# First RMS norm of the next token block moved into the last layer's FFN, with private staging views for the final norm

A Trainium2 kernel in raw Bass for eight cores, reviewed for correctness before it was run.

## The reference

~~~python
import jax, jax.numpy as jnp
from jax import lax
import numpy as np
D_MODEL = 1024
BATCH = 16
SEQ = 4096
DEPTH = 4
N_MIXERS = 3
N_CONV_LAYERS = (DEPTH + 2) // 3
N_SG_LAYERS = (DEPTH + 1) // 3
N_MLA_LAYERS = DEPTH // 3
CONV_WIDTH = 31
SG_CHUNK = 128
SG_GROUPS = 8
SG_DIM = D_MODEL
SG_GROUP_DIM = SG_DIM // SG_GROUPS
MLA_HEADS = 8
MLA_NOPE_DIM = 128
MLA_ROPE_DIM = 64
MLA_V_DIM = 128
MLA_QK_DIM = MLA_NOPE_DIM + MLA_ROPE_DIM
MLA_Q_RANK = 384
MLA_KV_RANK = 256
MLA_DOWN_DIM = MLA_Q_RANK + MLA_KV_RANK + MLA_ROPE_DIM
ROPE_THETA = 10000.0
ATTN_BLOCK = 128
D_FF = 4 * D_MODEL
EPS = 1e-6
kernel_name = "interleaved_conv_gmlp_mla_trunk"
def rms_norm(x, g):
    xf = x.astype(jnp.float32)
    y = xf * lax.rsqrt(jnp.mean(xf * xf, axis=-1, keepdims=True) + EPS)
    return (y * g.astype(jnp.float32)).astype(x.dtype)
def layer_norm(x, g, b):
    xf = x.astype(jnp.float32)
    mu = jnp.mean(xf, axis=-1, keepdims=True)
    xc = xf - mu
    y = xc * lax.rsqrt(jnp.mean(xc * xc, axis=-1, keepdims=True) + EPS)
    return (y * g.astype(jnp.float32) + b.astype(jnp.float32)).astype(x.dtype)
def conformer_conv(h, w_in, b_in, dw, dw_b, ln_g, ln_b, w_out, b_out):
    z = h @ w_in + b_in
    a, gate = jnp.split(z, 2, axis=-1)
    z = a * jax.nn.sigmoid(gate)
    z = lax.conv_general_dilated(
        z, dw[:, None, :], window_strides=(1,), padding=[(CONV_WIDTH - 1, 0)],
        dimension_numbers=("NWC", "WIO", "NWC"), feature_group_count=D_MODEL) + dw_b
    z = jax.nn.silu(layer_norm(z, ln_g, ln_b))
    return z @ w_out + b_out
def spatial_gating(h, w_in, b_in, ln_g, ln_b, w_s, b_s, w_out, b_out):
    B, S, _ = h.shape
    z = jax.nn.gelu(h @ w_in + b_in, approximate=False)
    u, v = jnp.split(z, 2, axis=-1)
    v = layer_norm(v, ln_g, ln_b)
    v = v.reshape(B, S // SG_CHUNK, SG_CHUNK, SG_GROUPS, SG_GROUP_DIM)
    mask = jnp.tril(jnp.ones((SG_CHUNK, SG_CHUNK), dtype=bool))
    w = jnp.where(mask[None], w_s, jnp.zeros((), w_s.dtype))
    s = jnp.einsum('gts,bnsgc->bntgc', w, v) + b_s.T[:, :, None]
    return (u * s.reshape(B, S, SG_DIM)) @ w_out + b_out
def rope_angles(positions):
    inv_freq = ROPE_THETA ** (-(jnp.arange(0, MLA_ROPE_DIM, 2, dtype=jnp.float32) / MLA_ROPE_DIM))
    ang = positions.astype(jnp.float32)[..., None] * inv_freq
    return jnp.cos(ang), jnp.sin(ang)
def apply_rope(x, cos, sin):
    xf = x.astype(jnp.float32)
    x1, x2 = jnp.split(xf, 2, axis=-1)
    return jnp.concatenate([x1 * cos - x2 * sin, x2 * cos + x1 * sin], axis=-1).astype(x.dtype)
def causal_block_attention(q, k, v):
    B, S, H, Dq = q.shape
    nb = S // ATTN_BLOCK
    qb = q.reshape(B, nb, ATTN_BLOCK, H, Dq).transpose(1, 0, 2, 3, 4)
    k_pos = jnp.arange(S)
    scale = MLA_QK_DIM ** -0.5
    def one_block(args):
        q_blk, i = args
        s = jnp.einsum('bqhd,bkhd->bhqk', q_blk, k, preferred_element_type=jnp.float32) * scale
        q_pos = i * ATTN_BLOCK + jnp.arange(ATTN_BLOCK)
        s = jnp.where(k_pos[None, :] <= q_pos[:, None], s, -jnp.inf)
        p = jax.nn.softmax(s, axis=-1).astype(v.dtype)
        return jnp.einsum('bhqk,bkhd->bqhd', p, v)
    o = lax.map(one_block, (qb, jnp.arange(nb)))
    return o.transpose(1, 0, 2, 3, 4).reshape(B, S, H, MLA_V_DIM)
def mla(h, positions, w_down, q_norm, kv_norm, w_uq, w_ukv, w_out):
    B, S, _ = h.shape
    lat = h @ w_down
    q_lat, kv_lat, k_rope = jnp.split(lat, [MLA_Q_RANK, MLA_Q_RANK + MLA_KV_RANK], axis=-1)
    q = (rms_norm(q_lat, q_norm) @ w_uq).reshape(B, S, MLA_HEADS, MLA_QK_DIM)
    kv = (rms_norm(kv_lat, kv_norm) @ w_ukv).reshape(B, S, MLA_HEADS, MLA_NOPE_DIM + MLA_V_DIM)
    q_nope, q_rope = jnp.split(q, [MLA_NOPE_DIM], axis=-1)
    k_nope, v = jnp.split(kv, [MLA_NOPE_DIM], axis=-1)
    cos, sin = rope_angles(positions)
    q_rope = apply_rope(q_rope, cos[:, :, None, :], sin[:, :, None, :])
    k_rope = apply_rope(k_rope, cos, sin)
    q = jnp.concatenate([q_nope, q_rope], axis=-1)
    k = jnp.concatenate([k_nope, jnp.broadcast_to(k_rope[:, :, None, :], (B, S, MLA_HEADS, MLA_ROPE_DIM))], axis=-1)
    o = causal_block_attention(q, k, v)
    return o.reshape(B, S, MLA_HEADS * MLA_V_DIM) @ w_out
def squared_relu_mlp(h, w_up, w_down):
    return jnp.square(jax.nn.relu(h @ w_up)) @ w_down
def setup_inputs(seed: int = 0) -> dict:
    key = jax.random.key(seed)
    ks = jax.random.split(key, 32)
    f32 = jnp.float32
    res = (2.0 * DEPTH) ** -0.5
    def nrm(k, shape, scale):
        return jax.random.normal(k, shape, f32) * scale
    def gain(k, shape):
        return 1.0 + 0.05 * jax.random.normal(k, shape, f32)
    x = jax.random.normal(ks[0], (BATCH, SEQ, D_MODEL), f32)
    offset = jax.random.randint(ks[1], (BATCH, 1), 0, 1024, dtype=jnp.int32)
    positions = offset + jnp.arange(SEQ, dtype=jnp.int32)[None, :]
    nc, ns, nm = N_CONV_LAYERS, N_SG_LAYERS, N_MLA_LAYERS
    return {
        "x": x,
        "positions": positions,
        "mix_norm": gain(ks[2], (DEPTH, D_MODEL)),
        "conv_w_in": nrm(ks[3], (nc, D_MODEL, 2 * D_MODEL), D_MODEL ** -0.5),
        "conv_b_in": nrm(ks[4], (nc, 2 * D_MODEL), 0.02),
        "conv_dw": nrm(ks[5], (nc, CONV_WIDTH, D_MODEL), CONV_WIDTH ** -0.5),
        "conv_dw_b": nrm(ks[6], (nc, D_MODEL), 0.02),
        "conv_ln_g": gain(ks[7], (nc, D_MODEL)),
        "conv_ln_b": nrm(ks[8], (nc, D_MODEL), 0.02),
        "conv_w_out": nrm(ks[9], (nc, D_MODEL, D_MODEL), D_MODEL ** -0.5 * res),
        "conv_b_out": nrm(ks[10], (nc, D_MODEL), 0.02),
        "sg_w_in": nrm(ks[11], (ns, D_MODEL, 2 * SG_DIM), D_MODEL ** -0.5),
        "sg_b_in": nrm(ks[12], (ns, 2 * SG_DIM), 0.02),
        "sg_ln_g": gain(ks[13], (ns, SG_DIM)),
        "sg_ln_b": nrm(ks[14], (ns, SG_DIM), 0.02),
        "sg_w_spatial": nrm(ks[15], (ns, SG_GROUPS, SG_CHUNK, SG_CHUNK), SG_CHUNK ** -0.5),
        "sg_b_spatial": 1.0 + nrm(ks[16], (ns, SG_GROUPS, SG_CHUNK), 0.1),
        "sg_w_out": nrm(ks[17], (ns, SG_DIM, D_MODEL), SG_DIM ** -0.5 * res),
        "sg_b_out": nrm(ks[18], (ns, D_MODEL), 0.02),
        "mla_w_down": nrm(ks[19], (nm, D_MODEL, MLA_DOWN_DIM), D_MODEL ** -0.5),
        "mla_q_norm": gain(ks[20], (nm, MLA_Q_RANK)),
        "mla_kv_norm": gain(ks[21], (nm, MLA_KV_RANK)),
        "mla_w_uq": nrm(ks[22], (nm, MLA_Q_RANK, MLA_HEADS * MLA_QK_DIM), MLA_Q_RANK ** -0.5),
        "mla_w_ukv": nrm(ks[23], (nm, MLA_KV_RANK, MLA_HEADS * (MLA_NOPE_DIM + MLA_V_DIM)), MLA_KV_RANK ** -0.5),
        "mla_w_out": nrm(ks[24], (nm, MLA_HEADS * MLA_V_DIM, D_MODEL), (MLA_HEADS * MLA_V_DIM) ** -0.5 * res),
        "ffn_norm": gain(ks[25], (DEPTH, D_MODEL)),
        "ffn_w_up": nrm(ks[26], (DEPTH, D_MODEL, D_FF), D_MODEL ** -0.5),
        "ffn_w_down": nrm(ks[27], (DEPTH, D_FF, D_MODEL), D_FF ** -0.5 * res),
        "final_norm": gain(ks[28], (D_MODEL,)),
    }
def reference(x, positions, mix_norm, conv_w_in, conv_b_in, conv_dw, conv_dw_b, conv_ln_g, conv_ln_b,
              conv_w_out, conv_b_out, sg_w_in, sg_b_in, sg_ln_g, sg_ln_b, sg_w_spatial, sg_b_spatial,
              sg_w_out, sg_b_out, mla_w_down, mla_q_norm, mla_kv_norm, mla_w_uq, mla_w_ukv, mla_w_out,
              ffn_norm, ffn_w_up, ffn_w_down, final_norm):
    for i in range(DEPTH):
        kind, j = i % N_MIXERS, i // N_MIXERS
        h = rms_norm(x, mix_norm[i])
        if kind == 0:
            y = conformer_conv(h, conv_w_in[j], conv_b_in[j], conv_dw[j], conv_dw_b[j],
                               conv_ln_g[j], conv_ln_b[j], conv_w_out[j], conv_b_out[j])
        elif kind == 1:
            y = spatial_gating(h, sg_w_in[j], sg_b_in[j], sg_ln_g[j], sg_ln_b[j],
                               sg_w_spatial[j], sg_b_spatial[j], sg_w_out[j], sg_b_out[j])
        else:
            y = mla(h, positions, mla_w_down[j], mla_q_norm[j], mla_kv_norm[j],
                    mla_w_uq[j], mla_w_ukv[j], mla_w_out[j])
        x = x + y
        x = x + squared_relu_mlp(rms_norm(x, ffn_norm[i]), ffn_w_up[i], ffn_w_down[i])
    return rms_norm(x, final_norm)
~~~

## The kernel before

This version passed the check below.

Parts that the change does not touch are left out, as marked.

~~~python
import math
import numpy as np
import concourse.bass as bass
import concourse.mybir as mybir
from concourse.bass_utils import run_bass_kernel_spmd
F32 = mybir.dt.float32
BF16 = mybir.dt.bfloat16
I32 = mybir.dt.int32
AF = mybir.ActivationFunctionType
ALU = mybir.AluOpType
D = 1024
DFF = 4096
EPS = 1e-6
CW = 31
TB = 512
NCORES = 8
V_MIX, V_FFN, V_FIN, V_CONV, V_SG, V_MLA, V_ROPE, NVEC = 0, 32, 64, 72, 216, 248, 253, 256
class LT:
    __slots__ = ("name", "last_w", "readers", "pend")
    def __init__(self, name):
        self.name = name
        self.last_w = []
        self.readers = {}
        self.pend = None
class Eng:
    def __init__(self, name, eng, sem, inorder_self=False):
        self.name = name
        self.eng = eng
# ... lines 29 to 41 left out
class FW:
    def __init__(self, nc):
        self.nc = nc
        self.pe = Eng("pe", nc.tensor, nc.alloc_semaphore("sem_pe"), inorder_self=True)
        self.act = Eng("act", nc.scalar, nc.alloc_semaphore("sem_act"))
        self.dve = Eng("dve", nc.vector, nc.alloc_semaphore("sem_dve"))
        self.pool = Eng("pool", nc.gpsimd, nc.alloc_semaphore("sem_pool"))
        self.sp = Eng("sp", nc.sync, nc.alloc_semaphore("sem_sp"))
        self.q_sp = DmaQ(self.sp, [nc.alloc_semaphore(f"dsp{i}") for i in range(12)])
        self.q_pool = DmaQ(self.pool, [nc.alloc_semaphore(f"dpl{i}") for i in range(12)])
        self.q_act = DmaQ(self.act, [nc.alloc_semaphore(f"dac{i}") for i in range(6)])
    def _waits(self, E, reads, writes, extra=None, append=False):
        need = {}
        def req(ev):
# ... lines 56 to 76 left out
        for k, (s, v) in need.items():
            if E.seen.get(k, 0) < v:
                E.eng.wait_ge(s, v)
                E.seen[k] = v
                E.nwait += 1
    def op(self, E, fn, reads=(), writes=(), signal=True, app=False):
        self._waits(E, reads, writes, append=app)
        ins = fn()
        E.nins += 1
# ... lines 86 to 106 left out
    def dma(self, Q, out_ap, in_ap, reads=(), writes=(), append=False, **kw):
        E = Q.E
# ... lines 109 to 111 left out
        extra = (sem, 16 * cnt) if cnt > 0 else None
        self._waits(E, reads, writes, extra, append=append)
        E.eng.dma_start(out=out_ap, in_=in_ap, **kw).then_inc(sem, 16)
        E.nins += 1
# ... lines 116 to 127 left out
GB = 1024
# ... lines 129 to 140 left out
class Arena:
    def __init__(self, nc, name, nbytes):
        self.n = nbytes
        self.tt = nc.alloc_sbuf_tensor(name, [128, nbytes // 2], BF16)
        self.lts = [LT(f"{name}.{i}") for i in range((nbytes + GB - 1) // GB)]
    def view(self, off, shape, dt, dims=None):
        esz = 2 if dt == BF16 else 4
        n = 1
        for d_ in shape[1:]:
            n *= d_
        assert off % GB == 0 and off + n * esz <= self.n, (off, n * esz, self.n)
        ap = self.tt[0:shape[0], off // 2:(off + n * esz) // 2]
        if esz == 4:
            ap = ap.bitcast(dt)
        if len(shape) == 3:
            ap = ap.rearrange("p (a b) -> p a b", a=shape[1])
        elif len(shape) == 4:
            ap = ap.rearrange("p (a b c) -> p a b c", a=shape[1], b=shape[2])
        return V(ap, self.lts[off // GB:(off + n * esz + GB - 1) // GB], esz)
class One:
    def __init__(self, t, name):
# ... lines 162 to 166 left out
class Task:
    def __init__(self, gen):
        self.gen = gen
        self.done = False
UNIT = 16384
RING = {"conv": (0, 1, 2), "sg": (0, 1, 2), "mla": (0, 1, 2), "ffn": (0, 1, 2, 3, 4)}
class WMan:
    def __init__(self, stages):
# ... lines 175 to 178 left out
        self.k = 0
        self.ready = []
    def pump(self):
        while self.k < len(self.todo):
            n, fn = self.todo[self.k]
            ok = set(range(5))
            for m in range(max(self.cur, 0), n + 1):
                ok &= set(RING[self.stages[m][0]])
            pick = [u for u in self.free if u in ok]
            if not pick:
                return
            u = pick[0]
            self.free.remove(u)
            self.ready.append((u, fn(u)))
            self.k += 1
    def enter(self):
        self.cur += 1
        self.pump()
    def get(self):
        self.pump()
        h = self.ready.pop(0)
        if h[1].keep is not None:
            h[1].keep()
        return h
    def release(self, h):
        self.free.append(h[0])
        self.pump()
def build_program(S, NSEQ, layer_kinds):
    assert S % TB == 0 and NSEQ == 2
    NBT = S // TB
    nc = bass.Bass("TRN2", target_bir_lowering=False)
    try:
        nc.allow_low_precision("bf16 matmul operands with fp32 accumulation")
# ... lines 212 to 218 left out
    PE, ACT, DVE, POOL, SP = fw.pe, fw.act, fw.dve, fw.pool, fw.sp
    nL = len(layer_kinds)
    def din(name, shape, dt=F32):
        return nc.dram_tensor(name, list(shape), dt, kind="ExternalInput").ap()
    def dscr(name, shape, dt):
        return nc.dram_tensor(name, list(shape), dt, kind="Internal").ap()
    x_d = din("x", [NSEQ, D, S])
    pos_d = din("pos", [NSEQ, S], I32)
    vecs_d = din("vecs", [128, NVEC])
    wup_d = din("ffn_w_up", [4, D, DFF])
    wdn_d = din("ffn_w_down", [4, DFF, D])
# ... lines 230 to 241 left out
    y_d = nc.dram_tensor("y", [NSEQ, D, S], F32, kind="ExternalOutput").ap()
# ... lines 243 to 247 left out
    sb_scr = dscr("sb_scr", [128, 1024], F32)
    kT_lt = [[LT(f"kT{s}.{c}") for c in range(NBT)] for s in range(NSEQ)]
    v_lt = [[LT(f"v{s}.{c}") for c in range(NBT)] for s in range(NSEQ)]
    kr_lt = [[LT(f"kr{s}.{c}") for c in range(NBT)] for s in range(NSEQ)]
    dg_lt = [[LT(f"dg{l}.{g}") for g in range(16)] for l in range(2)]
    ws_lt = [LT("ws")]
    sb_lt = [LT("sb")]
    NU = 7
    UN = Arena(nc, "unit", NU * UNIT)
    MISC = Arena(nc, "misc", 16384)
    KRA = Arena(nc, "krb", 8192)
    lbx = Arena(nc, "lbx", 2048).view(0, [128, 2, TB], BF16)
    Xt = nc.alloc_sbuf_tensor("xt", [128, 2, 8, TB], F32)
    Xl = [[LT(f"x{s}.{c}") for c in range(8)] for s in range(2)]
    Ht = nc.alloc_sbuf_tensor("ht", [128, 2, 8, TB], BF16)
    Hl = [[LT(f"h{s}.{c}") for c in range(8)] for s in range(2)]
    NT = 6
    Tb = [One(nc.alloc_sbuf_tensor(f"tmp{i}", [128, TB], F32), f"tmp{i}") for i in range(NT)]
    AR = [One(nc.alloc_sbuf_tensor(f"rms{s}", [128, TB], F32), f"rms{s}") for s in range(2)]
    ZH = [[One(nc.alloc_sbuf_tensor(f"zh{l}_{s}", [128, 16, 16], BF16), f"zh{l}_{s}") for s in range(2)] for l in range(2)]
    st = nc.alloc_sbuf_tensor("st", [128, 64], F32)
    st_l = [[LT("st0")], [LT("st1")]]
    vecs = One(nc.alloc_sbuf_tensor("vecs_sb", [128, NVEC], F32), "vecs")
    ones = One(nc.alloc_sbuf_tensor("ones", [128, 128], BF16), "ones")
    ob = One(nc.alloc_sbuf_tensor("ob", [128, 128], BF16), "ob")
    tri = One(nc.alloc_sbuf_tensor("tri", [128, 128], BF16), "tri")
    i2 = One(nc.alloc_sbuf_tensor("i2", [128, 64], BF16), "i2")
    cst = One(nc.alloc_sbuf_tensor("cst", [128, 4], F32), "cst")
    def X(s, c):
        return Xt[:, s, c, :]
    def H(s, c):
        return Ht[:, s, c, :]
    def vcol(k):
        return vecs.t[:, k:k + 1]
    ps_t = nc.alloc_psum_tensor("ps", [128, 4096], F32)
    psb = [One(ps_t[:, i * 512:(i + 1) * 512], f"ps{i}") for i in range(8)]
    ps_k = [0]
    t_k = [0]
    def psum():
        b = psb[ps_k[0] % 6]
        ps_k[0] += 1
        return b
    def tmp():
        b = Tb[t_k[0] % NT]
        t_k[0] += 1
        return b
    bg = []
    def spawn(gen):
        t = Task(gen)
        bg.append(t)
        return t
    def tick():
        for t in list(bg):
            if t.done:
                continue
            try:
                next(t.gen)
            except StopIteration:
                t.done = True
                bg.remove(t)
    def finish(t):
        while not t.done:
            tick()
    def later(fn):
        def g():
            yield
            fn()
        spawn(g())
    def mm(p_ap, p, lhsT, rhs, start, stop, reads, signal):
        fw.op(PE, lambda: nc.tensor.matmul(p_ap, lhsT=lhsT, rhs=rhs, start=start, stop=stop),
              reads=reads, writes=p.all, signal=signal)
    def act(out, in_, func, reads, writes, app=False, **kw):
        fw.op(ACT, lambda: nc.scalar.activation(out=out, in_=in_, func=func, **kw), reads=reads, writes=writes, app=app)
    def tt(out, a, b, op, reads, writes):
        fw.op(DVE, lambda: nc.vector.tensor_tensor(out=out, in0=a, in1=b, op=op), reads=reads, writes=writes)
    def ts(out, a, s1, s2, op0, op1, reads, writes):
        kw = {} if op1 is None else {"op1": op1}
        fw.op(DVE, lambda: nc.vector.tensor_scalar(out=out, in0=a, scalar1=s1, scalar2=s2, op0=op0, **kw),
              reads=reads, writes=writes)
    def stt(out, a, sc, b, op0, op1, reads, writes, app=False):
        fw.op(DVE, lambda: nc.vector.scalar_tensor_tensor(out=out, in0=a, scalar=sc, in1=b, op0=op0, op1=op1),
              reads=reads, writes=writes, app=app)
    def vcopy(out, in_, reads, writes):
        fw.op(DVE, lambda: nc.vector.tensor_copy(out=out, in_=in_), reads=reads, writes=writes)
    idf = tmp()
    idb = tmp()
    idv = idf.t[:, 0:128]
    idbv = idb.t[:].bitcast(BF16)[:, 0:128]
    fw.op(POOL, lambda: nc.gpsimd.memset(idv, 0.0), writes=idf.all)
    fw.op(POOL, lambda: nc.gpsimd.affine_select(out=idv, in_=idv, pattern=[[-1, 128]], compare_op=ALU.not_equal,
                                                fill=1.0, base=0, channel_multiplier=1), reads=idf.all, writes=idf.all)
    tt(i2.t[:], idv[:, 0:64], idv[:, 64:128], ALU.add, idf.all, i2.all)
    fw.op(DVE, lambda: nc.vector.memset(ones.t[:], 1.0), writes=ones.all)
    fw.op(DVE, lambda: nc.vector.memset(ob.t[:], 0.0), writes=ob.all)
    fw.op(DVE, lambda: nc.vector.memset(ob.t[0:64, 0:64], 1.0), writes=ob.all)
    fw.op(DVE, lambda: nc.vector.memset(ob.t[64:128, 64:128], 1.0), writes=ob.all)
    fw.op(DVE, lambda: nc.vector.memset(cst.t[:, 0:1], EPS), writes=cst.all)
    idf2 = tmp()
    idv2 = idf2.t[:, 0:128]
    fw.op(POOL, lambda: nc.gpsimd.memset(idv2, 1.0), writes=idf2.all)
    fw.op(POOL, lambda: nc.gpsimd.affine_select(out=idv2, in_=idv2, pattern=[[1, 128]], compare_op=ALU.is_ge,
                                                fill=0.0, base=0, channel_multiplier=-1), reads=idf2.all, writes=idf2.all)
    vcopy(tri.t[:], idv2, idf2.all, tri.all)
    fw.dma(fw.q_sp, vecs.t[:], vecs_d, writes=vecs.all)
    def unit(u):
        return UN.view(u * UNIT, [128, UNIT // 2], BF16)
# ... lines 354 to 359 left out
    def w_mla_d(u):
        v = UN.view(u * UNIT, [128, 8, 768], BF16)
        src = mwd_d.rearrange("(k p) n -> p k n", p=128)
        fw.dma(fw.q_pool, v.t[:, :, 0:704], src, writes=v.all)
        fw.dma(fw.q_pool, v.t[:, :, 704:736], src[:, :, 672:704], writes=v.all, append=True)
        fw.dma(fw.q_pool, v.t[:, :, 736:768], src[:, :, 640:672], writes=v.all, append=True)
        return v
    def w_mla_q(u):
        v = UN.view(u * UNIT, [128, 3, 8, 256], BF16)
        src = mwq_d.rearrange("(k p) (h e) -> p k h e", p=128, e=192)
        for k in range(3):
            fw.dma(fw.q_pool, v.t[:, k, :, 0:192], src[:, k], writes=v.all, append=(k > 0))
            fw.dma(fw.q_pool, v.t[:, k, :, 192:224], src[:, k, :, 160:192], writes=v.all, append=True)
            fw.dma(fw.q_pool, v.t[:, k, :, 224:256], src[:, k, :, 128:160], writes=v.all, append=True)
        return v
    def w_mla_kv(u):
        v = UN.view(u * UNIT, [128, 2, 2, 1024], BF16)
        src = mwkv_d.rearrange("(k p) (h w e) -> p k w h e", p=128, w=2, e=128)
        for k in range(2):
            for w in range(2):
                fw.dma(fw.q_pool, v.t[:, k, w, :].rearrange("p (h e) -> p h e", h=8), src[:, k, w],
                       writes=v.all, append=(k + w > 0))
        return v
    wc_scr = {}
    def cached(key, bt, fn, shape):
        n_ = 1
        for d_ in shape[1:]:
            n_ *= d_
        if key not in wc_scr:
            wc_scr[key] = (dscr(f"wc_{key}", [128, n_], BF16), [LT(f"wc_{key}")])
        scr, lt = wc_scr[key]
        def f(u):
            if bt == 0:
                v = fn(u)
                v.keep = lambda: fw.dma(fw.q_sp, scr, UN.view(u * UNIT, [128, n_], BF16).t, reads=v.all, writes=lt)
            else:
                v = UN.view(u * UNIT, shape, BF16)
                fw.dma(fw.q_pool, UN.view(u * UNIT, [128, n_], BF16).t, scr, reads=lt, writes=v.all)
            return v
        return f
    def stage_loads(li, bt):
        kind = layer_kinds[li]
        F8 = [128, 8, 1024]
        if kind == "conv":
            cj = li // 3
            m = [(f"ci{cj}a", w_full(cwin_d[cj][:, 0:1024]), F8), (f"ci{cj}g", w_full(cwin_d[cj][:, 1024:2048]), F8),
                 (f"co{cj}", w_full(cwout_d[cj]), F8)]
        elif kind == "sg":
            m = [("siu", w_full(swin_d[0][:, 0:1024]), F8), ("siv", w_full(swin_d[0][:, 1024:2048]), F8),
                 ("so", w_full(swout_d[0]), F8)]
        else:
            m = [("md", w_mla_d, [128, 8, 768]), ("mq", w_mla_q, [128, 3, 8, 256]), ("mkv", w_mla_kv, [128, 2, 2, 1024]),
                 ("mo", w_full(mwo_d), F8)]
        up = [(f"up{li}_{q}", w_full(wup_d[li][:, q * 1024:(q + 1) * 1024]), F8) for q in range(4)]
        dn = [(f"dn{li}_{q}", w_full(wdn_d[li][q * 1024:(q + 1) * 1024, :]), F8) for q in range(4)]
        f = [up[0], up[1], dn[0], dn[1], up[2], up[3], dn[2], dn[3]]
        return [(kind, [cached(k_, bt, fn, sh) for k_, fn, sh in m]), ("ffn", [cached(k_, bt, fn, sh) for k_, fn, sh in f])]
    WM = WMan([sg_ for bt in range(NBT) for li in range(nL) for sg_ in stage_loads(li, bt)])
    out_evs = []
    def sqacc(s, c):
        if c == 0:
            act(AR[s].t[:], X(s, c), AF.Square, [Xl[s][c]], AR[s].all)
        else:
            t = tmp()
            act(t.t[:], X(s, c), AF.Square, [Xl[s][c]], t.all)
            later(lambda: tt(AR[s].t[:], AR[s].t[:], t.t[:], ALU.add, AR[s].all + t.all, AR[s].all))
    def resid(s, oc, p, bias, last):
        if bias is None:
            tt(X(s, oc), p.t[:], X(s, oc), ALU.add, p.all + [Xl[s][oc]], [Xl[s][oc]])
        else:
            stt(X(s, oc), p.t[:], vcol(bias + oc), X(s, oc), ALU.add, ALU.add,
                p.all + [Xl[s][oc]] + vecs.all, [Xl[s][oc]])
        if last:
            sqacc(s, oc)
    def norm_task(s, gk, done=None):
        yield
        yield
        hi, lo = H(s, 0), H(s, 1)
        vcopy(hi, AR[s].t[:], AR[s].all, [Hl[s][0]])
        tt(lo, AR[s].t[:], hi, ALU.subtract, AR[s].all + [Hl[s][0]], [Hl[s][1]])
        yield
        yield
        p = psum()
        mm(p.t[:], p, ones.t[:], hi, True, False, ones.all + [Hl[s][0]], False)
        mm(p.t[:], p, ones.t[:], lo, False, True, ones.all + [Hl[s][1]], True)
        act(AR[s].t[:], p.t[:], AF.Ln, p.all + cst.all, AR[s].all, scale=1.0 / D, bias=cst.t[:, 0:1])
        act(AR[s].t[:], AR[s].t[:], AF.Exp, AR[s].all, AR[s].all, scale=-0.5)
        yield
        for c in range(8):
            if done is None:
                stt(H(s, c), X(s, c), vcol(gk + c), AR[s].t[:], ALU.mult, ALU.mult,
                    [Xl[s][c]] + AR[s].all + vecs.all, [Hl[s][c]])
            else:
                stt(X(s, c), X(s, c), vcol(gk + c), AR[s].t[:], ALU.mult, ALU.mult,
                    [Xl[s][c]] + AR[s].all + vecs.all, [Xl[s][c]])
                done(c)
            if c % 2 == 1:
                yield
    def load_x(s, bt):
        for c in range(8):
            fw.dma(fw.q_sp, X(s, c), x_d[s, c * 128:(c + 1) * 128, bt * TB:(bt + 1) * TB], writes=[Xl[s][c]])
    def first_norm(s):
        for c in range(8):
            sqacc(s, c)
            yield
        yield from norm_task(s, V_MIX)
    def last_norm(s, bt):
        def store(c):
            out_evs.append(fw.dma(fw.q_sp, y_d[s, c * 128:(c + 1) * 128, bt * TB:(bt + 1) * TB], X(s, c),
                                  reads=[Xl[s][c]]))
        yield from norm_task(s, V_FIN, store)
        if bt + 1 < NBT:
            load_x(s, bt + 1)
            yield
            yield from first_norm(s)
    nt = [None, None]
    def next_norm(s, li, bt):
        if li < nL:
            nt[s] = spawn(norm_task(s, V_MIX + 8 * li))
        else:
            nt[s] = spawn(last_norm(s, bt))
    def proj(s, wo, bias, li, hook=None):
        for oc in range(8):
            p = psum()
            for k in range(8):
                mm(p.t[:], p, wo[1].t[:, k, oc * 128:(oc + 1) * 128], H(s, k), k == 0, k == 7,
                   wo[1].part(k * 1024, 1024) + [Hl[s][k]], k == 7)
            resid(s, oc, p, bias, True)
            if hook is not None:
                hook(oc)
            tick()
        nt[s] = spawn(norm_task(s, V_FFN + 8 * li))
    def ffn(li, bt):
        WM.enter()
        aT = [UN.view((5 + s) * UNIT, [128, 16, TB], BF16) for s in range(2)]
        for h in range(2):
            for q in range(2):
                wu = WM.get()
                for s in range(2):
                    if h == 0 and q == 0:
                        finish(nt[s])
                    for fc in range(8):
                        p = psum()
                        for k in range(8):
                            mm(p.t[:], p, wu[1].t[:, k, fc * 128:(fc + 1) * 128], H(s, k), k == 0, k == 7,
                               wu[1].part(k * 1024, 1024) + [Hl[s][k]], k == 7)
                        t = tmp()
                        o = q * 8 + fc
                        al = aT[s].part(o * TB, TB)
                        act(t.t[:], p.t[:], AF.Relu, p.all, t.all)
                        if fc % 2 == 0:
                            tt(aT[s].t[:, o, :], t.t[:], t.t[:], ALU.mult, t.all, al)
                        else:
                            act(aT[s].t[:, o, :], t.t[:], AF.Square, t.all, al)
                        tick()
                WM.release(wu)
            wd = [WM.get(), WM.get()]
            for s in range(2):
                for oc in range(8):
                    p = psum()
                    for k in range(16):
                        w = wd[k // 8][1]
                        mm(p.t[:], p, w.t[:, k % 8, oc * 128:(oc + 1) * 128], aT[s].t[:, k, :], k == 0, k == 15,
                           w.part((k % 8) * 1024, 1024) + aT[s].part(k * TB, TB), k == 15)
                    resid(s, oc, p, None, h == 1)
                    tick()
                if h == 1:
                    next_norm(s, li + 1, bt)
            WM.release(wd[0])
            WM.release(wd[1])
    def conv(li, bt):
        cj = li // 3
        cv = V_CONV + 72 * cj
        WM.enter()
        wa, wg = WM.get(), WM.get()
        NW2 = 8
        W2 = [UN.view(3 * UNIT + i * 4096, [128, 32, 64], BF16) for i in range(NW2)]
        cT = UN.view(5 * UNIT, [128, 8, TB], F32)
        G = UN.view(6 * UNIT, [128, 16, 272], BF16)
        cbr = [MISC.view(i * GB, [128, TB], BF16) for i in range(3)]
        c2r = [MISC.view((3 + i) * GB, [128, TB], BF16) for i in range(3)]
        wv = MISC.view(6 * GB, [128, 512], F32)
        if bt == 0:
            fw.dma(fw.q_sp, wv.t, cdw_d[cj], writes=wv.all)
        seq = [(s, g) for s in range(2) for g in range(16)]
        fk = [0]
        def fill():
            if fk[0] >= len(seq):
                return
            s, g = seq[fk[0]]
            w2 = W2[fk[0] % NW2]
            fk[0] += 1
            flat = w2.t.rearrange("p a b -> p (a b)")
            if bt == 0 and s == 0:
                tt(w2.t, i2.t[:].unsqueeze(1).to_broadcast([128, 32, 64]),
                   wv.t[:, g * 32:(g + 1) * 32].unsqueeze(2).to_broadcast([128, 32, 64]), ALU.mult,
                   i2.all + wv.all, w2.all)
                fw.dma(fw.q_sp, dg_scr[cj, g], flat, reads=w2.all, writes=[dg_lt[cj][g]])
            else:
                fw.dma(fw.q_sp, flat, dg_scr[cj, g], reads=[dg_lt[cj][g]], writes=w2.all)
        for _ in range(NW2):
            fill()
        uk = [0]
        def ln_task(s, p1, p2):
            yield
            m, r = tmp(), tmp()
            mv, rv = m.t[:, 0:256], r.t[:, 0:256]
            ts(mv, p1.t[:, 0:256], 1.0 / D, None, ALU.mult, None, p1.all, m.all)
            tt(rv, mv, mv, ALU.mult, m.all, r.all)
            stt(rv, p2.t[:, 0:256], 1.0 / D, rv, ALU.mult, ALU.subtract, p2.all + r.all, r.all)
            a = AR[s]
            mr, rs = a.t[:, 0:256], a.t[:, 256:512]
            act(rs, rv, AF.Ln, r.all + cst.all, a.all, bias=cst.t[:, 0:1])
            act(rs, rs, AF.Exp, a.all, a.all, scale=-0.5)
            tt(mr, mv, rs, ALU.mult, m.all + a.all, a.all)
            yield
            for oc in range(8):
                c3 = cT.t[:, oc, :].rearrange("p (i u) -> p i u", i=2)
                cl = cT.part(oc * TB, TB)
                tt(c3, c3, rs.unsqueeze(1).to_broadcast([128, 2, 256]), ALU.mult, cl + a.all, cl)
                tt(c3, c3, mr.unsqueeze(1).to_broadcast([128, 2, 256]), ALU.subtract, cl + a.all, cl)
                for i in range(2):
                    g = 2 * oc + i
                    for po in range(2):
                        pr = slice(64 * po, 64 * po + 64)
                        ov = Ht[64 * i:64 * i + 64, s, oc, :].rearrange("p (u two) -> p two u", two=2)[:, po, :]
                        act(ov, cT.t[pr, oc, i * 256:(i + 1) * 256], AF.Silu, cl + vecs.all, [Hl[s][oc]], app=i + po > 0,
                            scale=vecs.t[pr, cv + 32 + g:cv + 33 + g], bias=vecs.t[pr, cv + 48 + g:cv + 49 + g])
                yield
        lnt = [None, None]
        for s in range(2):
            finish(nt[s])
            zh = ZH[cj][s]
            if bt == 0:
                fw.op(DVE, lambda: nc.vector.memset(G.t[:, :, 0:16], 0.0), writes=G.all)
            else:
                vcopy(G.t[:, :, 0:16], zh.t[:], zh.all, G.all)
            for oc in range(8):
                pa = psum()
                for k in range(8):
                    mm(pa.t[:], pa, wa[1].t[:, k, oc * 128:(oc + 1) * 128], H(s, k), k == 0, k == 7,
                       wa[1].part(k * 1024, 1024) + [Hl[s][k]], k == 7)
                pg = psum()
                for k in range(8):
                    mm(pg.t[:], pg, wg[1].t[:, k, oc * 128:(oc + 1) * 128], H(s, k), k == 0, k == 7,
                       wg[1].part(k * 1024, 1024) + [Hl[s][k]], k == 7)
                t = tmp()
                act(t.t[:], pg.t[:], AF.Sigmoid, pg.all + vecs.all, t.all, bias=vcol(cv + 8 + oc))
                for i in range(2):
                    hf = slice(64 * i, 64 * i + 64)
                    g = 2 * oc + i
                    for ph in range(2):
                        a_ = pa.t[hf, :].rearrange("p (u two) -> p two u", two=2)[:, ph, :]
                        b_ = t.t[hf, :].rearrange("p (u two) -> p two u", two=2)[:, ph, :]
                        stt(G.t[64 * ph:64 * ph + 64, g, 16:272], a_, vecs.t[hf, cv + oc:cv + oc + 1], b_,
                            ALU.add, ALU.mult, pa.all + vecs.all + t.all, G.part(g * 272, 272), app=ph > 0)
                tick()
            vcopy(zh.t[:], G.t[:, :, 256:272], G.all, zh.all)
            if s == 1:
                WM.release(wa)
                WM.release(wg)
            p1, p2 = psb[6], psb[7]
            def stats(oc, cb, c2):
                for i in range(2):
                    f, l = (oc == 0 and i == 0), (oc == 7 and i == 1)
                    mm(p1.t[:, 0:256], p1, ob.t[:], cb.t[:, i * 256:(i + 1) * 256], f, l, ob.all + cb.all, i == 1)
                    mm(p2.t[:, 0:256], p2, ob.t[:], c2.t[:, i * 256:(i + 1) * 256], f, l, ob.all + c2.all, i == 1)
            for oc in range(8):
                p = psum()
                for i in range(2):
                    g = 2 * oc + i
# ... lines 631 to 633 left out
                    for dl in range(16):
                        mm(p.t[:, i * 256:(i + 1) * 256], p, wm[:, dl * 128:(dl + 1) * 128],
                           G.t[:, g, 16 - dl:272 - dl], dl == 0, dl == 15,
                           w2.all + G.part(g * 272, 272), dl == 15)
# ... lines 638 to 640 left out
                for i in range(2):
                    g = 2 * oc + i
                    act(cT.t[:, oc, i * 256:(i + 1) * 256], p.t[:, i * 256:(i + 1) * 256], AF.Identity,
                        p.all + vecs.all, cl, app=i > 0, bias=vcol(cv + 16 + g))
                act(c2.t, cT.t[:, oc, :], AF.Square, cl, c2.all)
                vcopy(cb.t, cT.t[:, oc, :], cl, cb.all)
                if oc == 7:
                    tick()
                    stats(7, cb, c2)
                else:
                    later(lambda oc=oc, cb=cb, c2=c2: stats(oc, cb, c2))
                    tick()
            lnt[s] = spawn(ln_task(s, p1, p2))
        wo = WM.get()
        for s in range(2):
            finish(lnt[s])
            proj(s, wo, cv + 64, li)
        WM.release(wo)
    def sg(li, bt):
        WM.enter()
        wu, wv = WM.get(), WM.get()
        uT = [UN.view((3 + s) * UNIT, [128, 8, TB], F32) for s in range(2)]
        vf = UN.view(5 * UNIT, [128, 4, D], F32)
        vn = [UN.view(6 * UNIT + s * 8192, [128, 4, D], BF16) for s in range(2)]
        bv = MISC.view(0, [128, D], F32)
        Bb = MISC.view(4 * GB, [128, 8, 128], F32)
        wsm = MISC.view(8 * GB, [128, 8, 128], BF16)
        fw.dma(fw.q_sp, bv.t, sbv_d.partition_broadcast(128), writes=bv.all)
        wsf = wsm.t.rearrange("p g t -> p (g t)")
        Bf = Bb.t.rearrange("p g t -> p (g t)")
        if bt == 0:
            fw.dma(fw.q_pool, wsf, swsT_d, writes=wsm.all)
            fw.dma(fw.q_sp, Bf, sbs_d.partition_broadcast(128), writes=Bb.all)
            tt(wsm.t, wsm.t, tri.t[:].unsqueeze(1).to_broadcast([128, 8, 128]), ALU.mult, wsm.all + tri.all, wsm.all)
            for hh in range(2):
                p = psum()
                mm(p.t[:], p, ones.t[:], wsf[:, hh * 512:(hh + 1) * 512], True, True, ones.all + wsm.all, True)
                for g4 in range(4):
                    g = hh * 4 + g4
                    stt(Bb.t[:, g, :], p.t[:, g4 * 128:(g4 + 1) * 128], vcol(V_SG + 16 + g), Bb.t[:, g, :],
                        ALU.mult, ALU.add, p.all + vecs.all + Bb.all, Bb.all)
            fw.dma(fw.q_sp, ws_scr, wsf, reads=wsm.all, writes=ws_lt)
            fw.dma(fw.q_sp, sb_scr, Bf, reads=Bb.all, writes=sb_lt)
        else:
            fw.dma(fw.q_sp, wsf, ws_scr, reads=ws_lt, writes=wsm.all)
            fw.dma(fw.q_sp, Bf, sb_scr, reads=sb_lt, writes=Bb.all)
        def upart(s):
            finish(nt[s])
            for oc in range(8):
                p = psum()
                for k in range(8):
                    mm(p.t[:], p, wu[1].t[:, k, oc * 128:(oc + 1) * 128], H(s, k), k == 0, k == 7,
                       wu[1].part(k * 1024, 1024) + [Hl[s][k]], k == 7)
                act(uT[s].t[:, oc, :], p.t[:], AF.Gelu, p.all + vecs.all, uT[s].part(oc * TB, TB), bias=vcol(V_SG + oc))
                tick()
        def vpart(s):
            c = s * 32
            sl = st_l[s]
            for j in range(4):
                vl = vf.part(j * D, D)
                for fh in range(2):
                    p = psum()
                    for k in range(8):
                        mm(p.t[:], p, H(s, k)[:, j * 128:(j + 1) * 128], wv[1].t[:, k, fh * 512:(fh + 1) * 512],
                           k == 0, k == 7, wv[1].part(k * 1024, 1024) + [Hl[s][k]], k == 7)
                    t = tmp()
                    tt(t.t[:], p.t[:], bv.t[:, fh * 512:(fh + 1) * 512], ALU.add, p.all + bv.all, t.all)
                    q = c + fh * 4 + j
                    act(vf.t[:, j, fh * 512:(fh + 1) * 512], t.t[:], AF.Gelu, t.all, vl + sl, accum_out=st[:, q:q + 1])
                    tick()
                t = tmp()
                act(t.t[:].bitcast(BF16), vf.t[:, j, :], AF.Square, vl, t.all + sl, accum_out=st[:, c + 8 + j:c + 9 + j])
            return spawn(vn_task(s))
        def vn_task(s):
            c = s * 32
            sl = st_l[s]
            yield
            m, q2, e, r = (st[:, c + o:c + o + 4] for o in (0, 8, 12, 16))
            tt(m, m, st[:, c + 4:c + 8], ALU.add, sl, sl)
            ts(m, m, 1.0 / D, None, ALU.mult, None, sl, sl)
            tt(e, m, m, ALU.mult, sl, sl)
            stt(q2, q2, 1.0 / D, e, ALU.mult, ALU.subtract, sl, sl)
            act(r, q2, AF.Ln, sl + cst.all, sl, bias=cst.t[:, 0:1])
            act(r, r, AF.Exp, sl, sl, scale=-0.5)
            yield
            for j in range(4):
                ts(vn[s].t[:, j, :], vf.t[:, j, :], st[:, c + j:c + j + 1], st[:, c + 16 + j:c + 17 + j],
                   ALU.subtract, ALU.mult, vf.part(j * D, D) + sl, vn[s].part(j * D, D))
                yield
        def spart(s):
            for g in range(8):
                p = psum()
                for j in range(4):
                    mm(p.t[:, j * 128:(j + 1) * 128], p, vn[s].t[:, j, g * 128:(g + 1) * 128], wsm.t[:, g, :], True, True,
                       vn[s].part(j * D, D) + wsm.all, j == 3)
                t = tmp()
                t3 = t.t[:].rearrange("p (j t) -> p j t", j=4)
                p3 = p.t[:].rearrange("p (j t) -> p j t", j=4)
                stt(t3, p3, vcol(V_SG + 8 + g), Bb.t[:, g, :].unsqueeze(1).to_broadcast([128, 4, 128]), ALU.mult, ALU.add,
                    p.all + vecs.all + Bb.all, t.all)
                tt(H(s, g), t.t[:], uT[s].t[:, g, :], ALU.mult, t.all + uT[s].part(g * TB, TB), [Hl[s][g]])
        upart(0)
        ta = vpart(0)
# ... lines 744 to 750 left out
        def hook(oc):
            if oc == 3:
# ... lines 753 to 755 left out
                spart(1)
        proj(0, wo, V_SG + 24, li, hook)
        proj(1, wo, V_SG + 24, li)
        WM.release(wo)
    CS = [MISC.view((6 + 2 * s) * GB, [128, TB], F32) for s in range(2)]
    def rope_task(s, bt):
        PI = math.pi
        A_, B_, C_ = (MISC.view(o * GB, [128, TB], F32) for o in (10, 12, 14))
        posi = A_.t.bitcast(I32)
        ci = C_.t.bitcast(I32)
        fw.dma(fw.q_sp, posi, pos_d[s, bt * TB:(bt + 1) * TB].partition_broadcast(128), writes=A_.all)
        yield
        vcopy(B_.t, posi, A_.all, B_.all)
        ts(B_.t, B_.t, vcol(V_ROPE), None, ALU.mult, None, B_.all + vecs.all, B_.all)
        ts(A_.t, B_.t, 1.0 / (2 * PI), None, ALU.mult, None, B_.all, A_.all)
        yield
        vcopy(ci, A_.t, A_.all, C_.all)
        vcopy(A_.t, ci, C_.all, A_.all)
        stt(A_.t, A_.t, -2 * PI, B_.t, ALU.mult, ALU.add, A_.all + B_.all, A_.all)
        yield
        ts(B_.t, A_.t, PI, -2 * PI, ALU.is_gt, ALU.mult, A_.all, B_.all)
        tt(A_.t, A_.t, B_.t, ALU.add, A_.all + B_.all, A_.all)
        stt(B_.t, A_.t, -1.0, A_.t, ALU.mult, ALU.max, A_.all, B_.all)
        yield
        act(CS[s].t[64:128, :], A_.t[64:128, :], AF.Sin, A_.all + vecs.all, CS[s].all,
            scale=vecs.t[64:128, V_ROPE + 1:V_ROPE + 2])
        act(CS[s].t[0:64, :], B_.t[0:64, :], AF.Sin, B_.all + vecs.all, CS[s].all, scale=-1.0,
            bias=vecs.t[0:64, V_ROPE + 2:V_ROPE + 3])
    rope_t = [None]
    def rope_both(bt):
        yield from rope_task(0, bt)
        yield
        yield from rope_task(1, bt)
    def mla(li, bt):
        t0 = bt * TB
# ... lines 791 to 798 left out
        vst = [UN.view((5 + s) * UNIT + 8192, [128, 8, 4, 128], BF16) for s in range(2)]
        krst = [MISC.view((2 + s) * GB, [128, TB], BF16) for s in range(2)]
        def latn_task(s):
            yield
# ... lines 803 to 978 left out
        LAG = 2
# ... lines 980 to 1059 left out
_CACHE = {}
def kernel(**inputs):
    S = inputs["x"].shape[1]
    B = inputs["x"].shape[0]
# ... lines 1064 to 1072 left out
~~~

## The change

At a block boundary the tensor engine had to wait for the final norm, the reload of x and the first mix norm of the next block. The change streams the next block's x through four small staging buffers during the last FFN and computes its inverse RMS there. The normalised activations go into H as soon as the last up-projection has read the old ones. The final norm gets its own hi/lo scratch so that it no longer overwrites H, and X is reloaded behind it for the later residual add.

~~~diff
--- before.py
+++ after.py
@@ -430,19 +430,23 @@
             stt(X(s, oc), p.t[:], vcol(bias + oc), X(s, oc), ALU.add, ALU.add,
                 p.all + [Xl[s][oc]] + vecs.all, [Xl[s][oc]])
         if last:
             sqacc(s, oc)
+    FHL = [MISC.view((12 + i) * GB, [128, TB], BF16) for i in range(2)]
     def norm_task(s, gk, done=None):
         yield
         yield
-        hi, lo = H(s, 0), H(s, 1)
-        vcopy(hi, AR[s].t[:], AR[s].all, [Hl[s][0]])
-        tt(lo, AR[s].t[:], hi, ALU.subtract, AR[s].all + [Hl[s][0]], [Hl[s][1]])
+        if done is None:
+            hi, lo, hl, ll = H(s, 0), H(s, 1), [Hl[s][0]], [Hl[s][1]]
+        else:
+            hi, lo, hl, ll = FHL[0].t, FHL[1].t, FHL[0].all, FHL[1].all
+        vcopy(hi, AR[s].t[:], AR[s].all, hl)
+        tt(lo, AR[s].t[:], hi, ALU.subtract, AR[s].all + hl, ll)
         yield
         yield
         p = psum()
-        mm(p.t[:], p, ones.t[:], hi, True, False, ones.all + [Hl[s][0]], False)
-        mm(p.t[:], p, ones.t[:], lo, False, True, ones.all + [Hl[s][1]], True)
+        mm(p.t[:], p, ones.t[:], hi, True, False, ones.all + hl, False)
+        mm(p.t[:], p, ones.t[:], lo, False, True, ones.all + ll, True)
         act(AR[s].t[:], p.t[:], AF.Ln, p.all + cst.all, AR[s].all, scale=1.0 / D, bias=cst.t[:, 0:1])
         act(AR[s].t[:], AR[s].t[:], AF.Exp, AR[s].all, AR[s].all, scale=-0.5)
         yield
         for c in range(8):
@@ -469,16 +473,63 @@
                                   reads=[Xl[s][c]]))
         yield from norm_task(s, V_FIN, store)
         if bt + 1 < NBT:
             load_x(s, bt + 1)
-            yield
-            yield from first_norm(s)
+    RN = [MISC.view(2 * s * GB, [128, TB], F32) for s in range(2)]
+    PX = [MISC.view((4 + 2 * i) * GB, [128, TB], F32) for i in range(4)]
+    PHL = [MISC.view((14 + i) * GB, [128, TB], BF16) for i in range(2)]
+    px_k = [0]
+    def pre_load(s, c, bt):
+        b = PX[px_k[0] % 4]
+        px_k[0] += 1
+        fw.dma(fw.q_sp, b.t, x_d[s, c * 128:(c + 1) * 128, bt * TB:(bt + 1) * TB], writes=b.all)
+        return b
+    def pre_stats(bt):
+        for s in range(2):
+            rn = RN[s]
+            bufs = [pre_load(s, 0, bt), pre_load(s, 1, bt)]
+            yield
+            for c in range(8):
+                if c + 2 < 8:
+                    bufs.append(pre_load(s, c + 2, bt))
+                b = bufs[c]
+                if c == 0:
+                    act(rn.t, b.t, AF.Square, b.all, rn.all)
+                else:
+                    t = tmp()
+                    act(t.t[:], b.t, AF.Square, b.all, t.all)
+                    yield
+                    tt(rn.t, rn.t, t.t[:], ALU.add, rn.all + t.all, rn.all)
+            yield
+            hi, lo = PHL
+            vcopy(hi.t, rn.t, rn.all, hi.all)
+            tt(lo.t, rn.t, hi.t, ALU.subtract, rn.all + hi.all, lo.all)
+            yield
+            yield
+            p = psum()
+            mm(p.t[:], p, ones.t[:], hi.t, True, False, ones.all + hi.all, False)
+            mm(p.t[:], p, ones.t[:], lo.t, False, True, ones.all + lo.all, True)
+            act(rn.t, p.t[:], AF.Ln, p.all + cst.all, rn.all, scale=1.0 / D, bias=cst.t[:, 0:1])
+            act(rn.t, rn.t, AF.Exp, rn.all, rn.all, scale=-0.5)
+            yield
+    def pre_apply(s, bt, ready):
+        while not ready():
+            yield
+        bufs = [pre_load(s, 0, bt), pre_load(s, 1, bt)]
+        yield
+        for c in range(8):
+            if c + 2 < 8:
+                bufs.append(pre_load(s, c + 2, bt))
+            b = bufs[c]
+            stt(H(s, c), b.t, vcol(V_MIX + c), RN[s].t, ALU.mult, ALU.mult, b.all + RN[s].all + vecs.all, [Hl[s][c]])
+            if c % 2 == 1:
+                yield
     nt = [None, None]
     def next_norm(s, li, bt):
         if li < nL:
             nt[s] = spawn(norm_task(s, V_MIX + 8 * li))
         else:
-            nt[s] = spawn(last_norm(s, bt))
+            spawn(last_norm(s, bt))
     def proj(s, wo, bias, li, hook=None):
         for oc in range(8):
             p = psum()
             for k in range(8):
@@ -491,8 +542,10 @@
         nt[s] = spawn(norm_task(s, V_FFN + 8 * li))
     def ffn(li, bt):
         WM.enter()
         aT = [UN.view((5 + s) * UNIT, [128, 16, TB], BF16) for s in range(2)]
+        up_done = [False, False]
+        pre = li == nL - 1 and bt + 1 < NBT
         for h in range(2):
             for q in range(2):
                 wu = WM.get()
                 for s in range(2):
@@ -511,9 +564,15 @@
                             tt(aT[s].t[:, o, :], t.t[:], t.t[:], ALU.mult, t.all, al)
                         else:
                             act(aT[s].t[:, o, :], t.t[:], AF.Square, t.all, al)
                         tick()
+                    if h == 1 and q == 1:
+                        up_done[s] = True
                 WM.release(wu)
+            if h == 0 and pre:
+                ps_ = spawn(pre_stats(bt + 1))
+                nt[0] = spawn(pre_apply(0, bt + 1, lambda: ps_.done and up_done[0]))
+                nt[1] = spawn(pre_apply(1, bt + 1, lambda: nt[0].done and up_done[1]))
             wd = [WM.get(), WM.get()]
             for s in range(2):
                 for oc in range(8):
                     p = psum()
~~~

## The check

The check is the build for the chip, then a run in the instruction-level simulator with its race detector on. The run must end, and the outputs must be finite and agree with the reference within bounds. The ways it can end:

A. it passes
B. a data race: two accesses to the same memory (SBUF, PSUM or DRAM) that nothing orders, a PSUM bank conflict among them
C. a semaphore race: a wait that different increments can meet, or an increment or clear that is not ordered with a wait and can change what the wait sees
D. deadlock or hang: instructions wait on each other for ever, whether the build finds the cycle, the simulator stops, or the run times out
E. NaN or inf turns up in an output or on the way
F. wrong values: finite, but they differ from the reference by more than the check allows
G. a read of memory that was never written or still holds another tile's data, or an access out of bounds
H. the build refuses the kernel: no space, an operand or instruction that the hardware rules do not allow, or a check of the builder such as low-precision accumulation
I. the chip stops the program with an error

## The review, before the run

**MISC overlays (highest risk).** In KiB, `RN` takes 0–4, `PX` 4–12, `FHL` 12–14 and `PHL` 14–16. They are disjoint and end exactly at 16384, so `view`'s assert holds.
- Conv places `cbr`/`c2r` at 0–6 and `wv` at 6–8. `wv` is read only under `if bt == 0 and s == 0`, and those fills are emitted before that layer's FFN.
- sg reloads `bv`, `Bb` and `wsm` in every block. The rope temporaries at 10–16 are rewritten in every block.
- Physical order comes from the per-KiB LTs. The remaining question is emission order, which the tick counts settle.

**pre_stats.** It yields 1+7+1+2+1 = 12 times per sequence, so it is done on tick 25. It is spawned after the h=0 up phase, which leaves 16 ticks in the h=0 down phase and 32 in the h=1 up phase. It ends at q=0, s=1, the first fc.

**pre_apply.**
- `up_done[0]` is set after q=1, s=0. `pre_apply(0)` then needs 6 of the 8 ticks of q=1, s=1.
- `pre_apply(1)` starts on the first h=1 down tick and finishes on the sixth of 16.
- Both end before conv of the next block writes `cbr` over `RN`. `finish(nt[0])` alone would not have protected `RN[1]`, but the counts do.

**H.** The last reads of H(s) are the h=1, q=1 matmuls, emitted before `up_done[s] = True`. The `stt(H(s, c), ...)` writes take `Hl[s][c]`, so they wait on PE. The final norm no longer touches H because `done` selects `FHL`; otherwise it would overwrite the prepared H(s,0) and H(s,1).

**FHL shared by both sequences.** `last_norm(0)` writes hi/lo on its third tick and emits the matmuls on its fifth, inside the eight ticks of the s=1 down loop. `last_norm(1)` is spawned after those eight ticks and writes `FHL` on conv tick 3. They do not interleave.

**X and AR, no longer covered by nt.**
- `load_x(s, bt + 1)` comes on the tenth tick of `last_norm`: conv tick 2 for s=0 and tick 10 for s=1.
- Conv's first `resid` on X comes after 32 ticks.
- `ln_task(0)` first touches AR[0] after 16 conv ticks, when `last_norm(0)` is finished.
- The y stores read `Xl`, and the reload lists `Xl` as writes, so the overwrite is ordered.

**PX ring.** At most three buffers are live of four. `px_k` stays consistent because the three generators run one after another, gated by `ps_.done` and `nt[0].done`.

**tmp ring.** A square is held across one tick, during which the main loop takes at most one of six buffers.

**PSUM.** The two stats matmuls are contiguous with start and then stop, and the bank is evacuated in the same step. The Trainium skill's PSUM page says that a first matmul clears the accumulate bits of its whole bank over the quadrants it writes. No other group is open in that bank, because each tick follows its evacuation.

**DMA.** `fw.dma` waits for the previous use of its semaphore through `extra` before reissuing. The Trainium skill's "DMA: Bandwidth & Descriptors" page asks for the full count per in-flight transfer, and this scheme keeps that. Every wait points at earlier emitted work, so no cycle appears. The unsignalled matmul is followed at once by a signalled one, as before.

**Closures, shapes, numerics.** `ps_` and `up_done` are bound before any call. `nt[0]` stays the `pre_apply` task until conv's `proj`. All views are [128, 512], in fp32 or bf16. The arithmetic matches `first_norm` plus `norm_task` with `V_MIX`, layer 0, and x is the fp32 input itself.

**Least trusted place.** `spawn(last_norm(s, bt))` drops the handle. In the last block nt[s] is the already finished FFN norm. If the unshown end of `build_program` only calls `finish(nt[s])`, the last stores would be cut off and y left partly unwritten. `later` tasks also live in `bg` without handles, so draining `bg` is the natural ending, but the listing does not show it.

A 80%, B 3%, C 1%, D 3%, E 4%, F 5%, G 2%, H 1%, I 1%

Forecast: A.

## The result

The version passed the check. It also gave the right result on a Trainium2 chip.

## Why

The arena's ownership records order physical accesses. They cannot repair a buffer that is logically overwritten before its reader has been emitted. That order comes from `tick()`, the `ready` gates and `finish`; where no gate or `finish` stands, the counts alone decide it. The ticks below are numbered from the spawn of `pre_stats`, and the FFN has 64 left: 16 down, 32 up and 16 down. The counts come from reading; the pass is consistent with them but does not test each one.

**H.** `pre_stats` has 24 yields and ends on tick 25. The q=1, s=0 loop of h=1 ends with tick 40, and only then does `up_done[s] = True` let `pre_apply(0)` go, on ticks 41 to 46. `pre_apply(1)` waits for the end of tick 48 and runs on ticks 49 to 54. Every `stt(H(s, c), ...)` is therefore emitted after the last up-projection matmul that reads that sequence's H, and `[Hl[s][c]]` makes DVE wait for PE. Setting the flag one q earlier could have let new activations in before those matmuls. The result would be finite wrong values with nothing unordered (not run).

**The prepared H against the final norm.** `last_norm(0)` is spawned after tick 56 and writes its hi and lo on tick 59. Prepared H(0,0) was written on tick 42. Had the old `hi, lo = H(s, 0), H(s, 1)` stayed, conv of the next block would have read the hi and lo parts of the sum of squares in two of its eight k-chunks (not run). The branch on `done` sends hi and lo to `FHL`.

**FHL is one pair for two sequences.** Sequence 0 writes it on tick 59 and emits its matmuls on tick 61. Sequence 1 is spawned after tick 64 and writes on tick 67. If both tasks had started on the same tick, the second would have written `FHL` two ticks before the first emitted its matmuls (not run).

**RN and PX in MISC.** The views fill 0–4, 4–12, 12–14 and 14–16 KiB without overlap. `cbr` of the next conv lies over `RN`, but conv writes it only after its eight gated-projection ticks, while the last read of `RN[1]` is on tick 53. `finish(nt[1])` comes later than the first `cbr` writes, so the tick margin protects `RN[1]`, not that call. `wv` under `PX` is read only for `bt == 0 and s == 0`. The PX ring holds three live tiles of four.

**X and AR.** `spawn(last_norm(s, bt))` no longer goes into `nt[s]`, so conv does not wait for it. `load_x` is emitted on the tenth tick of each `last_norm`, which is conv tick 2 and conv tick 10. The first `resid` follows at least 32 conv ticks, and its read of `Xl` then waits for the DMA. `ln_task(0)` takes AR[0] after 16 conv ticks, when `last_norm(0)` has ended. A conv with far fewer ticks would have emitted `resid` before the reload (not run).

**PSUM.** The added statistics group opens, closes and is evacuated within one step. `psum()` takes `ps_k[0] % 6`, so it never lands in `psb[6]` or `psb[7]`, where conv's statistics groups stay open across ticks.

**Numerics.** The chain of squares, hi/lo split, `Ln` and `Exp` is the one that `first_norm` used, on the same fp32 x.

**Not settled.** The number of blocks in the check is not shown. With `NBT` equal to 1, `pre` is false and most of the new code would not be emitted. The end of `build_program` is left out. The pass indicates that the last stores were emitted and reached y, but not which line saw to it.

## On a chip

The Trainium skill's page "DMA: Bandwidth & Descriptors" says that transfers sharing a semaphore can fill each other's count. In the code, `extra = (sem, 16 * cnt)` waits out the previous use before a semaphore is issued again. The version also gave the right result on a Trainium2 chip, though the number of runs and blocks is not shown.

## The review in hindsight

The forecast was right. The deciding step was to treat the ownership records as covering only physical order: "The remaining question is emission order, which the tick counts settle." The review then counted 25 ticks for `pre_stats`, the sixth of 16 for `pre_apply(1)`, conv ticks 2 and 10 for the reload, and conv tick 3 for the second use of `FHL`. Those numbers hold when recounted. It also saw that `finish(nt[0])` does not protect `RN[1]`.

One argument was right but left a case unnamed. "No other group is open in that bank, because each tick follows its evacuation" does not cover conv's statistics groups, which stay open across ticks. They do not weaken it: none is open while `pre_stats` runs, and their fixed banks lie outside the six that `psum()` hands out.

The place it trusted least, the dropped handle of `last_norm` in the last block, rests on lines that are left out. The pass answers it.

## What to carry to other kernels

When work moves from a waited-for task into the background, list every buffer whose order that wait used to give. For each one, check for a gate or count the steps to its next user, because dependency records enforce the order of emission, right or wrong. Scratch shared by two such tasks needs the same count between the last read of one and the first write of the other. When prepared data stays in a buffer longer than before, check each old use of that buffer as scratch.
